# A change to a kernel

A Trainium2 kernel in Tile. Each change is traced through the code before it is run; then its result is given, and at the end why.

## The inputs

From the reference program:

~~~python
D_MODEL = 1024
BATCH = 1
SEQ = 256
DEPTH = 2
CTX_LEN = 256
GRID_W = 64
HEAD_DIM = 64
BRANCH_W = D_MODEL // 2
ATT_HEADS = BRANCH_W // HEAD_DIM
ATT_KV_HEADS = 2
ATT_GROUP = ATT_HEADS // ATT_KV_HEADS
WINDOW = 128
BLOCK = 128
ROPE_BASE = 10000.0
NEG_INF = -1e30
RWKV_HEADS = BRANCH_W // HEAD_DIM
RWKV_W = RWKV_HEADS * HEAD_DIM
W_LORA = 64
A_LORA = 64
G_LORA = 128
DECAY_SCALE = 0.606531
GN_EPS = 64e-5
S5_W = BRANCH_W
S5_GROUP_CH = 16
S5_GROUPS = S5_W // S5_GROUP_CH
S5_STATE = 64
D_FF = 2816
FFN_RES = 0.5
N_BRANCH = 3
N_MOD = 9
ALPHA = (2.0 * DEPTH) ** 0.25
BETA = (8.0 * DEPTH) ** -0.25
LN_EPS = 1e-6
ATT_Q = ATT_HEADS * HEAD_DIM
ATT_KV = ATT_KV_HEADS * HEAD_DIM
ATT_IN = ATT_Q + 2 * ATT_KV
RWKV_IN = 3 * RWKV_W + 2 * W_LORA + A_LORA + G_LORA
N_IN = ATT_IN + RWKV_IN + S5_W + N_BRANCH * D_MODEL
F32 = jnp.float32
kernel_name = 'hybrid_dit_gqa_rwkv7_s5_block'
~~~

The reference program's inputs, by name, type and shape:

~~~text
x: float32 [1, 256, 1024]
c: float32 [1, 1024]
ctx: float32 [1, 256, 1024]
c_ctx: float32 [1024]
w_ada: float32 [2, 1024, 9216]
b_ada: float32 [2, 9216]
ln_g: float32 [2, 3, 1024]
ln_b: float32 [2, 3, 1024]
ffn_w_in: float32 [2, 2, 1024, 5632]
ffn_w_out: float32 [2, 2, 2816, 1024]
w_in: float32 [2, 1024, 6208]
attn_sink: float32 [2, 8]
rwkv_mu: float32 [2, 1856]
rwkv_w0: float32 [2, 2, 512]
rwkv_w2: float32 [2, 2, 64, 512]
rwkv_a0: float32 [2, 512]
rwkv_a2: float32 [2, 64, 512]
rwkv_g2: float32 [2, 128, 512]
rwkv_k_k: float32 [2, 512]
rwkv_k_a: float32 [2, 512]
rwkv_r_k: float32 [2, 8, 64]
rwkv_gn_g: float32 [2, 512]
rwkv_gn_b: float32 [2, 512]
s5_a_re: float32 [2, 2, 32, 64]
s5_a_im: float32 [2, 2, 32, 64]
s5_log_step: float32 [2, 2, 32]
s5_b_re: float32 [2, 32, 64, 16]
s5_b_im: float32 [2, 32, 64, 16]
s5_c_re: float32 [2, 32, 16, 64]
s5_c_im: float32 [2, 32, 16, 64]
s5_d: float32 [2, 512]
s5_glu_w: float32 [2, 512, 512]
s5_glu_b: float32 [2, 512]
branch_proj: float32 [2, 3, 512, 1024]
w_out: float32 [2, 1024, 1024]
~~~

## The kernel

This version passes the check below. Parts that the changes do not touch are left out, as marked.

~~~python
import math
from contextlib import ExitStack, nullcontext
import numpy as np
import concourse.bass as bass
import concourse.tile as tile
from concourse import mybir
from concourse._compat import with_exitstack
F32 = mybir.dt.float32
F32R = mybir.dt.float32r
AF = mybir.ActivationFunctionType
ALU = mybir.AluOpType
PSUM = bass.MemoryType.PSUM
DRAM = bass.MemoryType.DRAM
D = 1024
SEQ = 256
DEPTH = 2
DFF = 2816
NF = DFF // 128
ALPHA = (2.0 * DEPTH) ** 0.25
FFN_RES = 0.5
LN_EPS = 1e-6
P = 128
HIGH = 300
WB, NWA = (3, 3, 3), 5
HELD, NFIRST, AHEAD = 8, 5, 600
EARLY = ("AR", "BK", "bo", "v", "tm", "glo")
class Ctx:
    def __init__(self, ctx, tc):
        self.tc, self.nc = tc, tc.nc
        nc = self.nc
        self.cp = ctx.enter_context(tc.tile_pool(name="consts", bufs=1))
        self.wp = self.pool(ctx, "w")
        self.up = ctx.enter_context(tc.tile_pool(name="u", bufs=16))
        self.tp = ctx.enter_context(tc.tile_pool(name="tiny", bufs=2))
        self.dp = ctx.enter_context(tc.tile_pool(name="dram", bufs=1, space=DRAM))
        self.uid = 0
        self.mm = None
    def pool(self, es, name, bufs=1):
        return es.enter_context(self.tc.tile_pool(name=name, bufs=bufs, reuse_waits="tile"))
    def pools(self, es, name, slots, wbufs=None):
        self.sp = self.pool(es, f"s_{name}", slots)
        self.more_weights(es, name, wbufs)
    def more_weights(self, es, name, bufs):
        self.wps, self.wi = [(self.wp, WB)], 0
        if bufs:
            self.wps.append((self.pool(es, f"w_{name}"), bufs))
    def psum(self, es, name, nacc, nwide=0):
        self.ps = es.enter_context(self.tc.tile_pool(name=f"ps_{name}", bufs=3, space=PSUM, reuse_waits="tile"))
        self.nacc, self.nwide, self.ntmp = nacc, nwide, 8 - nacc - 2 * nwide
    def wide(self):
        return self.ps.tile([P, 2, 512], F32, name=self.n("pw"), tag="pw", bufs=self.nwide)
    def q(self, tag, bufs):
        return self.qp.tile([P, 512], F32, name=self.n(tag), tag=tag, bufs=bufs)
    def s(self, tag, bufs, dtype=F32):
        pool = self.ep if tag in EARLY else self.sp
        return pool.tile([P, 512], dtype, name=self.n(tag), tag=tag, bufs=bufs)
    def late(self, base, tag="late", bufs=12):
        return self.sp.tile([P, 512], F32, name=self.n(base), tag=tag, bufs=bufs)
    def load_x(self, src, after=None):
        nc, xt = self.nc, []
        for i in range(4):
            xt.append([self.late("x") for _ in range(2)])
            if src[i] is not None:
                for h in range(2):
                    nc.sync.dma_start(xt[i][h], src[i][:, h * 512:h * 512 + 512])
        return xt
    def uslot(self, dtype=F32R, base="u"):
        return self.up.tile([P, 512], dtype, name=self.n(base), tag="u")
    def n(self, base):
        self.uid += 1
        return f"{base}_{self.uid}"
    def slot(self, dtype=F32, base="s"):
        return self.sp.tile([P, 512], dtype, name=self.n(base), tag="s")
    def big(self, n, base):
        return self.sp.tile([P, n], F32, name=self.n(base), tag=base, bufs=1)
    def acc(self):
        return self.ps.tile([P, 512], F32, name=self.n("acc"), tag="acc", bufs=self.nacc)
    def tmp(self):
        return self.ps.tile([P, 512], F32, name=self.n("pt"), tag="pt", bufs=self.ntmp)
    def split_w(self, src, ahead=0, held=False):
        with self.tc.high_priority(offset=ahead) if ahead else nullcontext():
            return self.split(src, ahead and self.wi % 2, held)
    def split(self, src, aside, held):
        nc = self.nc
        pool, bufs = self.wps[self.wi % len(self.wps)]
        self.wi += 1
        raw, hi, lo = (self.slot(dt, tag) if held and tag != "wr" else pool.tile([P, 512], dt, name=self.n(tag), tag=tag, bufs=b)
                       for tag, dt, b in zip(("wr", "wh", "wl"), (F32, F32R, F32R), bufs))
        nc.sync.dma_start(raw.rearrange("p (k n) -> p k n", k=src.shape[1]), src)
        nc.scalar.copy(hi, raw)
        (nc.gpsimd if aside else nc.vector).tensor_tensor(lo, raw, hi.bitcast(F32), ALU.subtract)
        return hi, lo
    def columns(self, w, c, n=P, ahead=0):
        v = w.rearrange("(k p) n -> p k n", p=P)
        out, step = [], 512 // n
        for k0 in range(0, v.shape[1], step):
            hi, lo = self.split_w(v[:, k0:k0 + step, c:c + n], ahead)
            out += [(hi[:, i * n:i * n + n], lo[:, i * n:i * n + n]) for i in range(step)]
        return out
    def mm3(self, ps, wh, wl, xh, xl, first, last):
        nc = self.nc
        with self.tc.issue_after(self.mm) if first and self.mm is not None else nullcontext():
            nc.tensor.matmul(ps, wh, xh, start=first, stop=False)
        nc.tensor.matmul(ps, wh, xl, start=False, stop=False)
        i = nc.tensor.matmul(ps, wl, xh, start=False, stop=last)
        if last:
            self.mm = getattr(i, "ins", i)
    def sum(self, ps, ws, xs):
        for i, (w, x) in enumerate(zip(ws, xs)):
            self.mm3(ps, *w, *x, i == 0, i == len(ws) - 1)
    def rsqrt(self, out, var, eps):
        nc = self.nc
        shape = list(out.shape)
        t = self.tp.tile(shape, F32, name=self.n("rs"), tag="rs")
        e = self.tp.tile(shape, F32, name=self.n("re"), tag="re")
        nc.vector.tensor_scalar(t, var, eps, None, ALU.add)
        nc.gpsimd.memset(e, -0.5)
        nc.gpsimd.tensor_tensor(out, t, e, ALU.pow)
def ada(k, w_ada_l, b_ada_l, cond, groups, dst, rows_dram):
    nc = k.nc
    for chunks in groups:
        ps = k.tmp()
        n = len(chunks)
        m = 32 * n
        bt = k.sp.tile([P, 512], F32, name=k.n("mb"), tag="mb", bufs=1)
# ... lines 126 to 128 left out
        for kk in range(8):
            for ci, ch in enumerate(chunks):
                w = k.sp.tile([P, 512], F32, name=k.n("wa"), tag="wa", bufs=NWA)
# ... lines 132 to 135 left out
        rows = bt
# ... lines 137 to 146 left out
def ln_stats(k, halves):
    nc = k.nc
    st = k.tp.tile([P, 2, 6], F32, name=k.n("bs"), tag="bs", bufs=4)
    for i, h in enumerate(halves):
        nc.vector.bn_stats(st[:, i, :], h)
    return ln_aggr(k, st)
def ln_aggr(k, st):
    nc = k.nc
    ag = k.tp.tile([P, 2], F32, name=k.n("ag"), tag="ag", bufs=4)
    nc.vector.bn_aggr(ag, st)
    r = k.tp.tile([P, 1], F32, name=k.n("rstd"), tag="rstd", bufs=4)
    k.rsqrt(r, ag[:, 1:2], LN_EPS)
    return ag, r
class Modulate:
    def __init__(self, k, mods, shift, scale):
        self.k, self.mods, self.shift = k, mods, shift
        self.u = [k.uslot() for _ in range(8)], [k.uslot() for _ in range(8)]
        self.sc1 = k.tp.tile([P, 2, 8], F32, name=k.n("sc1"), tag="sc1")
        k.nc.vector.tensor_scalar(self.sc1, mods[:, :, scale * 8:scale * 8 + 8], 1.0, None, ALU.add)
    def stream(self, s, xt):
        k, nc = self.k, self.k.nc
        nrm = []
        for t in xt:
            ag, r = ln_stats(k, t)
            nb = k.tp.tile([P, 1], F32, name=k.n("nb"), tag="nb", bufs=4)
            nc.vector.scalar_tensor_tensor(nb, ag[:, 0:1], -1.0, r, ALU.mult, ALU.mult)
            nt = [k.slot(base="nrm") for _ in range(2)]
            for h in range(2):
                nc.scalar.activation(nt[h], t[h], AF.Identity, bias=nb, scale=r)
            nrm.append(nt)
        return lambda: self.features(s, nrm)
    def features(self, s, nrm):
        k, nc = self.k, self.k.nc
        sl = slice(s * 256, s * 256 + 256)
        for f in range(8):
# ... lines 182 to 186 left out
            v = k.sp.tile([P, 256], F32, name=k.n("v"), tag="v", bufs=2)
# ... lines 188 to 192 left out
            nc.gpsimd.tensor_tensor(lo, v, hi.bitcast(F32), ALU.subtract)
def bcast_rows(k, src_row, base, halves=(0, 1)):
    out = []
    for h in halves:
        t = k.late(base, *(("gate", 2) if base == "gate" else ()))
        k.nc.scalar.dma_start(t, src_row[h * 512:(h + 1) * 512].rearrange("(o n) -> o n", o=1).broadcast_to([P, 512]))
        out.append(t)
    return out
class Residual:
    def __init__(self, k, xt, gates, g_row, b_row, res):
        self.k, self.xt, self.res = k, xt, res
        self.gates = {(s, h): bcast_rows(k, gates[s], "gate", (h,))[0] for h in range(2) for s in range(len(gates))}
        self.g = bcast_rows(k, g_row, "g_bc")
        self.b = bcast_rows(k, b_row, "b_bc")
        self.st = {}
    def half(self, i, h, ps):
        k, nc = self.k, self.k.nc
        t = k.slot(base="rt")
        nc.vector.scalar_tensor_tensor(t, ps, self.res, self.gates[i // 2, h], ALU.mult, ALU.mult)
        x = self.xt[i][h]
        nc.vector.scalar_tensor_tensor(x, x, ALPHA, t, ALU.mult, ALU.add)
        if i not in self.st:
            self.st[i] = k.tp.tile([P, 2, 6], F32, name=k.n("rbs"), tag="rbs", bufs=6)
        nc.vector.bn_stats(self.st[i][:, h, :], x)
    def finish(self, i):
        k, nc = self.k, self.k.nc
        ag, r = ln_aggr(k, self.st[i])
        for h in range(2):
            x = self.xt[i][h]
            nc.vector.scalar_tensor_tensor(x, x, ag[:, 0:1], self.g[h], ALU.subtract, ALU.mult)
            nc.vector.scalar_tensor_tensor(x, x, r, self.b[h], ALU.mult, ALU.add)
def first_sums(k, w, cols, u, nstream, then):
    k.more_weights(None, None, None)
    sums = [k.acc() for _ in cols]
    for c, ps in zip(cols, sums):
        k.sum(ps[:, :256], k.columns(w, c, ahead=AHEAD), [(h[:, :256], l[:, :256]) for h, l in zip(*u)])
    if then:
        with k.tc.issue_after(k.mm):
            then()
    return sums
def other_sums(k, w, cols, u, sums):
    for c, ps in zip(cols, sums):
        k.sum(ps[:, 256:], k.columns(w, c), [(h[:, 256:], l[:, 256:]) for h, l in zip(*u)])
        yield ps
FFN_COLS = [part * DFF + f * P for f in range(NF) for part in range(2)]
def ffn(k, first, side, before, mods, mrows, base, w1, w2, g_row, b_row, u, close, nstream=2):
    nc = k.nc
    ntok = 256 * nstream
    hh, hl, sums = [], [], {}
    def elementwise(f):
        g, v = (sums.pop(2 * f + part) for part in range(2))
        sg = k.slot(base="sg")
        nc.scalar.activation(sg[:, :ntok], g[:, :ntok], AF.Silu)
        nc.vector.tensor_tensor(sg[:, :ntok], sg[:, :ntok], v[:, :ntok], ALU.mult)
        h_hi, h_lo = k.slot(F32R, "hh"), k.slot(F32R, "hl")
        nc.scalar.copy(h_hi[:, :ntok], sg[:, :ntok])
        nc.gpsimd.tensor_tensor(h_lo[:, :ntok], sg[:, :ntok], h_hi.bitcast(F32)[:, :ntok], ALU.subtract)
        hh.append(h_hi)
        hl.append(h_lo)
        side(f)
    ready = other_sums(k, w1, FFN_COLS, u, first) if nstream > 1 else iter(first)
    for i, c in enumerate(FFN_COLS):
        sums[i] = next(ready) if i < len(first) else drain(gemm_T(k, u, w1, c, ntok))
# ... lines 256 to 266 left out
    def products(ws, h, f, tiles):
        for i in tiles:
            n = count[i, h] = count.get((i, h), 0) + 1
            if n == 1:
                accs[i, h] = k.acc()
            tk, ps = slice(i * P, (i + 1) * P), accs[i, h]
            nc.tensor.matmul(ps, hh[f][:, tk], ws[0], start=n == 1, stop=False)
            nc.tensor.matmul(ps, hh[f][:, tk], ws[1], start=False, stop=False)
            nc.tensor.matmul(ps, hl[f][:, tk], ws[0], start=False, stop=n == nf)
        for i in tiles:
            if count[i, h] == nf:
                r.half(i, h, accs[i, h])
# ... lines 279 to 298 left out
ATT_IN = 768
DECAY = 0.606531
GN_EPS = 64e-5
C = 64
NCH = 8
PF = dict(mu=0, w0=15, a0=23, kk=27, ka=31, rk=35, gg=39, gb=43, d=47, gl=51)
NPF = 55
def load_pf(k, l, a):
    nc = k.nc
    rows = k.tp.tile([NPF, P], F32, name=k.n("pfr"), tag="pfr", bufs=1)
# ... lines 309 to 319 left out
    pf = k.tp.tile([P, NPF + 19], F32, name=k.n("pf"), tag="pf", bufs=2)
# ... lines 321 to 325 left out
def drain(g):
    while True:
        try:
            next(g)
        except StopIteration as e:
            return e.value
def gemm_T(k, u, w, c, tok=512):
    nc = k.nc
    uh, ul = u
    ws = k.columns(w, c)
    ps = k.acc()
    for kk in range(8):
        k.mm3(ps[:, :tok], *ws[kk], uh[kk][:, :tok], ul[kk][:, :tok], kk == 0, kk == 7)
        if kk % 2 and kk < 7:
            yield tok / 400
    return ps
def shift_mix(k, ps, pf, row, ns=2, tag=None):
    nc = k.nc
    zm = k.qp.tile([P, 2, 258], F32, name=k.n("zm"), tag="zm", bufs=1)
    nc.gpsimd.memset(zm[:, :, 0:1], 0.0)
    nc.gpsimd.memset(zm[:, :, 257:258], 0.0)
    p2 = ps.rearrange("p (s t) -> p s t", s=2)[:, :ns]
    nc.scalar.activation(zm[:, :ns, 1:257], p2, AF.Copy, scale=pf[:, NPF + row:NPF + row + 1])
    o = (k.s if tag[0] in ("v", "glo") else k.q)(*tag)
    o2 = o.rearrange("p (s t) -> p s t", s=2)[:, :ns]
    nc.vector.scalar_tensor_tensor(o2, p2, pf[:, row:row + 1], zm[:, :ns, 0:256], ALU.mult, ALU.add)
    nc.gpsimd.tensor_tensor(o2, o2, zm[:, :ns, 2:258], ALU.add)
    return o
class Rwkv:
    def __init__(self, k, l, a, u, w_in, pf, ctx_out):
        self.k, self.l, self.a, self.u, self.w, self.pf, self.ctx_out = k, l, a, u, w_in, pf, ctx_out
        self.ns = 1 + ctx_out
        self.tok = 256 * self.ns
        self.yd = k.dp.tile([512, 512], F32, name=k.n("rwy"), tag=f"rwy{l}")
    def common(self):
        k, nc, u, pf, tok = self.k, self.k.nc, self.u, self.pf, self.tok
        ps = yield from gemm_T(k, u, self.w, ATT_IN + 1536)
        self.wlo = shift_mix(k, ps, pf, 12, tag=("lo", 2))
        nc.scalar.activation(self.wlo, self.wlo, AF.Tanh)
        ps = yield from gemm_T(k, u, self.w, ATT_IN + 1664)
        self.alo = shift_mix(k, ps, pf, 13, tag=("lo", 2))
        ps = yield from gemm_T(k, u, self.w, ATT_IN + 1728, tok)
        self.glo = shift_mix(k, ps, pf, 14, self.ns, tag=("glo", 1))
        nc.scalar.activation(self.glo[:, :tok], self.glo[:, :tok], AF.Sigmoid)
    def col(self, name, i):
        c = PF[name] + i
        return self.pf[:, c:c + 1]
    def prep(self, p, res):
        k, nc, pf, tok, ns = self.k, self.k.nc, self.pf, self.tok, self.ns
        cs = slice(p * P, (p + 1) * P)
        lw = k.qp.tile([P, 2, P], F32, name=k.n("lw"), tag="lw", bufs=2)
# ... lines 377 to 384 left out
        zv = yield from gemm_T(k, self.u, self.w, ATT_IN + 1024 + p * P)
# ... lines 386 to 391 left out
        ss = k.tmp()
        nc.tensor.matmul(ss, k.ones_bd, sq, start=True, stop=True)
        nc.scalar.activation(sq, ss, AF.Sqrt, bias=k.eps12)
        nc.vector.reciprocal(sq, sq)
        nc.vector.tensor_tensor(kk, kk, sq, ALU.mult)
        pa = k.tmp()
        nc.tensor.matmul(pa, lw[:64, 1], self.alo[:64], start=True, stop=True)
        av = k.s("tm", 2)
        nc.scalar.activation(av, pa, AF.Sigmoid, bias=self.col("a0", p))
# ... lines 401 to 406 left out
        nc.vector.scalar_tensor_tensor(t[:, :tok], r[:, :tok], self.col("rk", p), kx[:, :tok], ALU.mult, ALU.mult)
        pb = k.tmp()
        nc.tensor.matmul(pb[:, :tok], k.ones_bd, t[:, :tok], start=True, stop=True)
        bonus = k.s("bo", 2)
        nc.vector.tensor_tensor(bonus[:, :tok], pb[:, :tok], v[:, :tok], ALU.mult)
        AR, BK = [], []
        pc = k.tp.tile([P, 2, NCH], F32, name=k.n("pc"), tag="pc", bufs=2)
        ch = lambda ap: ap.rearrange("p (n c) -> p n c", c=C)
        for d in range(2):
            pw = k.tmp()
            hs = slice(64 * d, 64 * d + 64)
            nc.tensor.matmul(pw, lw[hs, 0], self.wlo[hs], start=True, stop=True)
            sg = k.q("dc", 4)
            nc.scalar.activation(sg, pw, AF.Sigmoid, bias=self.col("w0", 4 * d + p))
# ... lines 421 to 428 left out
            last = cum.rearrange("p (s n c) -> p s n c", s=2, c=C)[:, :, :, C - 1]
            nc.gpsimd.tensor_copy(pc[:, d].rearrange("p (s n) -> p s n", s=2), last if d else last[:, ::-1])
            ar, bk = [None, None], [None, None]
            for st in range(2):
                if d == 0:
                    pos = slice(256, 512) if st == 0 else slice(0, 256)
                    at = pos
                else:
                    pos = slice(0, 256) if st == 0 else slice(256, 512)
                    at = slice(511, 255, -1) if st == 0 else slice(255, None, -1)
                A, B = k.s("AR", 8), k.s("BK", 4)
                A4 = A.rearrange("p (n x c) -> p n x c", x=2, c=C)
                B4 = B.rearrange("p (n x c) -> p n x c", x=2, c=C)
                nc.vector.tensor_tensor(A4[:, :, 0, :], ch(pex[:, pos]), ch(kk[:, at]), ALU.mult)
                if st or self.ctx_out:
                    nc.vector.tensor_tensor(A4[:, :, 1, :], ch(cum[:, pos]), ch(r[:, at]), ALU.mult)
                for h in range(2):
                    rows = slice(64 * h, 64 * h + 64)
                    e = nc.vector if h else nc.gpsimd
                    e.tensor_tensor(B4[rows, :, 1 - h, :], ch(pin[rows, pos]), ch(b[rows, at]), ALU.mult)
                    e.tensor_tensor(B4[rows, :, h, :], ch(pin[rows, pos]), ch(kx[rows, at]), ALU.mult)
                ar[st], bk[st] = A, B
            AR.append(ar)
            BK.append(bk)
            yield
        res.update(AR=AR, BK=BK, pc=pc, v=v, bonus=bonus, p=p)
    def front(self, pr):
        k, nc = self.k, self.k.nc
        AR, BK = pr["AR"], pr["BK"]
        G = [[k.sp.tile([P, 8, 128], F32, name=k.n("G"), tag="G", bufs=8) for _ in range(2)] for _ in range(2)]
        Gv = lambda u, h: G[u // 8][h][:, u % 8]
        for st in range(2):
            gw = 128 if st or self.ctx_out else 64
            for n2 in range(2):
                for h in range(2):
                    rows = slice(64 * h, 64 * h + 64)
                    pg = k.tmp().rearrange("p (x c) -> p x c", c=128)[:, :, :gw]
                    for j in range(4):
                        n, d = 2 * n2 + j // 2, j % 2
                        nc.tensor.matmul(pg[:, j], BK[d][st][rows, n * 128:n * 128 + 128],
                                         AR[d][st][rows, n * 128:n * 128 + gw], start=True, stop=True)
                    nc.vector.tensor_tensor(G[st][h][:, 4 * n2:4 * n2 + 4, :gw], pg,
                                            k.gmask[:, None, :gw].broadcast_to([P, 4, gw]), ALU.mult)
                    yield 1
        sysd = k.dp.tile([2, 16, 64, 64], F32, name=k.n("sysd"), tag="sysd", bufs=2)
        for st in range(2):
            for h in range(2):
                nc.sync.dma_start(sysd[h, 8 * st:8 * st + 8].rearrange("u s t -> s u t"), G[st][1 - h][64 * h:64 * h + 64, :, 0:64])
        A = k.sp.tile([P, 16, 16], F32, name=k.n("sysA"), tag="sysA", bufs=1)
# ... lines 478 to 481 left out
        T = k.sp.tile([P, 2, 16, 16], F32, name=k.n("sysT"), tag="sysT", bufs=1)
        prd = k.sp.tile([P, 225], F32, name=k.n("sysP"), tag="sysP", bufs=1)
        nc.gpsimd.memset(T[:, 0], 0.0)
        nc.gpsimd.memset(T[:, 0].rearrange("p c s -> p (c s)")[:, ::17], 1.0)
        for t in range(1, 16):
            prod = prd[:, :t * t].rearrange("p (c s) -> p c s", c=t)
            nc.vector.tensor_tensor(prod, T[:, 0, :t, :t], A[:, None, :t, t].broadcast_to([P, t, t]), ALU.mult)
            nc.vector.tensor_reduce(T[:, 0, :t, t], prod, mybir.AxisListType.X, ALU.add, negate=True)
            if t % 4 == 0:
                yield 3
# ... lines 492 to 497 left out
        X0 = k.sp.tile([P, 2, 16, C], F32, name=k.n("X0"), tag="X0", bufs=1)
        for h in range(2):
            nc.sync.dma_start(X0[64 * h:64 * h + 64], sysr[:, :, 16 * h:16 * h + 16].rearrange("x s u t -> s x u t"))
        pr.update(G=Gv, X0=X0)
        for _ in range(4):
            yield 2
    def back(self, pr):
        k, nc = self.k, self.k.nc
        BK, Gv, X0 = pr["BK"], pr["G"], pr["X0"]
        BT, Z = [], []
        for st in range(2):
            for n2 in range(2):
                z = k.s("Z", 4)
                for d in range(2):
                    pv = k.tmp()
                    for j in range(2):
                        n = 2 * n2 + j
                        tok = (0 if st else 4) + (3 - n if d else n)
                        for h in range(2):
                            rows = slice(64 * h, 64 * h + 64)
                            o = (2 * j + h) * C
                            nc.tensor.matmul(pv[rows, o:o + C], pr["v"][rows, tok * C:tok * C + C], k.ident[rows, rows],
                                             start=True, stop=True)
                    zv = z.rearrange("p (n d h c) -> p n d h c", n=2, d=2, h=2)
                    p4 = pv[:, :256].rearrange("p (n h c) -> p n h c", n=2, h=2)
                    if d:
                        vt = k.s("X", 5)[:, :256]
                        nc.scalar.copy(vt.rearrange("p (h n c) -> p n h c", n=2, h=2)[0:64, :, 0], p4[0:64, :, 0])
                        nc.scalar.copy(vt.rearrange("p (h n c) -> p n h c", n=2, h=2)[64:128, :, 1], p4[64:128, :, 1])
                        pv = k.tmp()
                        for h in range(2):
                            rows = slice(64 * h, 64 * h + 64)
                            nc.tensor.matmul(pv[rows, h * 128:h * 128 + 128], k.anti[rows], vt[rows, h * 128:h * 128 + 128], start=True, stop=True)
                        p4 = pv[:, :256].rearrange("p (h n c) -> p n h c", n=2, h=2)
                    for h in range(2):
                        rows = slice(64 * h, 64 * h + 64)
                        nc.scalar.copy(zv[rows, :, d, h], p4[rows, :, h])
                    yield 1
                Z.append(z)
            bt = []
            for h in range(2):
                rows = slice(64 * h, 64 * h + 64)
                pb = k.tmp()
                for j in range(8):
                    n, d = j // 2, j % 2
                    nc.tensor.transpose(pb[:, j * C:j * C + C], BK[d][st][rows, n * 128:n * 128 + 128], k.ident[rows, rows])
                t = k.s("BT", 4)
                nc.scalar.copy(t, pb)
                bt.append(t)
                yield 1
            BT.append(bt)
        mb = lambda m: m[:, None, :].broadcast_to([P, 8, C])
        u8 = lambda ap: ap.rearrange("p (u c) -> p u c", c=C)
        X2T = [None, None]
        def mm(lhs, rhs):
            ps = k.tmp()
            for j in range(8):
                for h in range(2):
                    rows = slice(64 * h, 64 * h + 64)
                    nc.tensor.matmul(ps[rows, j * C:(j + 1) * C], lhs(j, h, rows), rhs[rows, j * C:(j + 1) * C],
                                     start=True, stop=True)
            return ps
        def double(st):
            LT = lambda j, h, rows: Gv(8 * st + j, 1 - h)[rows, 0:64]
            of = lambda X: (lambda j, h, rows: X[rows, j * C:(j + 1) * C])
            x0t, x0 = (X0[:, x, 8 * st:8 * st + 8].rearrange("p u c -> p (u c)") for x in range(2))
            ps = mm(LT, x0)
            W0 = k.s("X", 5)
            nc.vector.tensor_tensor(u8(W0), u8(ps), mb(k.m16), ALU.mult)
            yield 2
            ps = mm(of(x0t), W0)
            X1 = k.s("X", 5)
            nc.vector.tensor_tensor(X1, x0, ps, ALU.subtract)
            yield 2
            ps = mm(of(W0), x0t)
            X1T = k.s("X", 5)
            nc.vector.tensor_tensor(X1T, x0t, ps, ALU.subtract)
            ps = mm(LT, X1)
            W1 = k.s("X", 5)
            nc.vector.tensor_tensor(u8(W1), u8(ps), mb(k.m32), ALU.mult)
            yield 2
            ps = mm(of(W1), X1T)
            X2T[st] = k.s("X2", 2)
            nc.vector.tensor_tensor(X2T[st], X1T, ps, ALU.subtract)
            yield 2
        yield from both(double(0), double(1))
        pr.update(BT=BT, Z=Z, T=X2T)
    def chain(self, pr):
        k, nc = self.k, self.k.nc
        AR, G = pr["AR"], pr["G"]
        o = pr["o"] = k.s("o", 1)
        S = None
        for st in range(2):
            out = st == 1 or self.ctx_out
            for n in range(4):
                Z = pr["Z"][2 * st + n // 2].rearrange("p (n d h c) -> p n d h c", n=2, d=2, h=2)[:, n % 2]
                BT = lambda d, h: pr["BT"][st][h][:, (2 * n + d) * C:(2 * n + d) * C + C]
                u0 = 8 * st + 2 * n
                py = k.tmp()
                for d in range(2):
                    for h in range(2):
                        rows, opp = slice(64 * h, 64 * h + 64), slice(64 - 64 * h, 128 - 64 * h)
                        o_ = py[opp, d * C:(d + 1) * C]
                        if S is not None:
                            nc.tensor.matmul(o_, AR[d][st][rows, n * 128:n * 128 + C], S[rows, d * C:(d + 1) * C],
                                             start=True, stop=False)
                        nc.tensor.matmul(o_, G(u0 + d, h)[rows, 0:64], Z[rows, d, h], start=S is None, stop=True)
                yield 1.5
                Y = k.sp.tile([P, 128], F32, name=k.n("Y"), tag="Y", bufs=2)
                nc.scalar.copy(Y, py[:, :128])
                pu = k.tmp()
                for d in range(2):
                    for h in range(2):
                        rows = slice(64 * h, 64 * h + 64)
                        c = (2 * n + d) * C
                        nc.tensor.matmul(pu[rows, d * C:(d + 1) * C], pr["T"][st][rows, c:c + C], Y[rows, d * C:(d + 1) * C],
                                         start=True, stop=True)
                for h in range(2):
                    rows = slice(64 * h, 64 * h + 64)
                    src = pu[rows, :128].rearrange("p (d c) -> p d c", d=2)
                    if h:
                        nc.vector.tensor_scalar(Z[rows, :, 1 - h], src, -1.0, None, ALU.mult)
                    else:
                        nc.scalar.mul(Z[rows, :, 1 - h], src, -1.0)
                yield 1.5
                last = st == 1 and n == 3
                Sn = None
                if not last:
                    pst = k.tmp()
                    for d in range(2):
                        for h in range(2):
                            rows = slice(64 * h, 64 * h + 64)
                            nc.tensor.matmul(pst[rows, d * C:(d + 1) * C], BT(d, h), Z[:, d, h], start=True, stop=True)
                    Sn = k.sp.tile([P, 128], F32, name=k.n("S"), tag="S", bufs=2)
                    add = pst[:, :128]
                    if S is not None:
                        nc.vector.tensor_tensor(Sn, S, add, ALU.add)
                        add = Sn
                    d2 = lambda ap: ap.rearrange("p (d c) -> p d c", d=2)
                    i = 4 * st + n
                    nc.vector.tensor_tensor(d2(Sn), d2(add), pr["pc"][:, :, i:i + 1].broadcast_to([P, 2, C]), ALU.mult)
                if out:
                    po = k.tmp()
                    for d in range(2):
                        for h in range(2):
                            rows = slice(64 * h, 64 * h + 64)
                            o_ = po[rows, d * C:(d + 1) * C]
                            if S is not None:
                                nc.tensor.matmul(o_, S[rows, d * C:(d + 1) * C], AR[d][st][rows, n * 128 + C:n * 128 + 128],
                                                 start=True, stop=False)
                            nc.tensor.matmul(o_, Z[:, d, h], G(u0 + d, h)[:, 64:128], start=S is None, stop=True)
                    for d in range(2):
                        c = ((3 - n if d else n) + (0 if st else 4)) * C
                        src = po[:, d * C:(d + 1) * C]
                        if d:
                            src = src[:, ::-1]
                        if n < 2:
                            nc.scalar.copy(o[:, c:c + C], src)
                        else:
                            nc.vector.tensor_tensor(o[:, c:c + C], o[:, c:c + C], src, ALU.add)
                S = Sn
                yield 1.5
    def finish(self, pr):
        k, nc, p, n = self.k, self.k.nc, pr["p"], self.tok
        o = pr["o"]
        pm = k.tmp()
        nc.tensor.matmul(pm[:, :n], k.ones_bd, o[:, :n], start=True, stop=True)
        dv = k.s("tm", 2)
        nc.vector.scalar_tensor_tensor(dv[:, :n], pm[:, :n], -1.0 / 64, o[:, :n], ALU.mult, ALU.add)
        nc.scalar.activation(o[:, :n], dv[:, :n], AF.Square)
        pv = k.tmp()
        nc.tensor.matmul(pv[:, :n], k.ones_bd, o[:, :n], start=True, stop=True)
        nc.scalar.activation(o[:, :n], pv[:, :n], AF.Sqrt, bias=k.epsgn, scale=1.0 / 64)
        nc.vector.reciprocal(o[:, :n], o[:, :n])
# ... lines 672 to 674 left out
        lg = k.sp.tile([P, P], F32, name=k.n("lg"), tag="lg", bufs=1)
        nc.sync.dma_start(lg, self.a["rwkv_g2"][self.l][:, p * P:(p + 1) * P])
        pg = k.tmp()
        nc.tensor.matmul(pg[:, :n], lg, self.glo[:, :n], start=True, stop=True)
        nc.vector.tensor_tensor(dv[:, :n], dv[:, :n], pg[:, :n], ALU.mult)
        nc.sync.dma_start(self.yd[p * P:(p + 1) * P, :n], dv[:, :n])
    def first(self):
        pr = self.pr = [{} for _ in range(4)]
        yield from self.common()
        yield from self.prep(0, pr[0])
        yield from self.front(pr[0])
        for p in range(2):
            yield from both(self.back(pr[p]), self.prep(p + 1, pr[p + 1]))
            yield from both(self.chain(pr[p]), self.front(pr[p + 1]))
            self.finish(pr[p])
            yield
        yield from both(self.back(pr[2]), self.prep(3, pr[3]))
    def last(self):
        pr = self.pr
        yield from both(self.chain(pr[2]), self.front(pr[3]))
        self.finish(pr[2])
        yield from self.back(pr[3])
        yield from self.chain(pr[3])
        self.finish(pr[3])
        yield
def both(a, b):
    for c in a:
        next(b, None)
        yield c
    yield from b
def split_slot(k, v, n=512):
    nc = k.nc
    hi, lo = k.uslot(), k.uslot()
    nc.scalar.copy(hi[:, :n], v[:, :n])
    nc.gpsimd.tensor_tensor(lo[:, :n], v[:, :n], hi.bitcast(F32)[:, :n], ALU.subtract)
    return hi, lo
def rwkv_consts():
    s = np.arange(128)[:, None] % 64
    t = np.arange(64)[None, :]
    gm = np.concatenate([(s < t), (s <= t)], 1)
    m16 = (s // 32 == t // 32) & (s // 16 % 2 == 1) & (t // 16 % 2 == 0)
    m32 = (s >= 32) & (t < 32)
    ob = (np.arange(128)[:, None] // 64 == np.arange(128)[None, :] // 64)
    anti = s + t == 63
    sm = np.broadcast_to((np.arange(512) % 64 != 0)[None, :], (128, 512))
    return [("ident", np.eye(128)), ("gmask", gm), ("m16", m16), ("m32", m32), ("ones_bd", ob), ("anti", anti), ("scanmask", sm)]
def setup_consts(k, arr, table):
    nc = k.nc
    n = arr.shape[1]
    t = k.cp.tile([P, n], F32, name="cst", tag="cst")
# ... lines 725 to 729 left out
    k.eps12 = k.cp.tile([P, 1], F32, name="eps12", tag="eps12")
    nc.vector.memset(k.eps12, 1e-12)
    k.sysr = [k.dp.tile([2, 64, 32, 64], F32, name=f"sysr{i}", tag=f"sysr{i}") for i in range(2)]
    k.epsgn = k.cp.tile([P, 1], F32, name="epsgn", tag="epsgn")
    nc.vector.memset(k.epsgn, GN_EPS)
L5 = 8
TWO_PI_A = 6.28125
TWO_PI_B = 0.0019350051879882812
TWO_PI_C = 3.019916050561733e-07
RND = 12582912.0
def cmul(nc, e, orr, oi, ar, ai, br, bi, t):
    e.tensor_tensor(orr, ar, br, ALU.mult)
    e.tensor_tensor(t, ai, bi, ALU.mult)
    e.tensor_tensor(orr, orr, t, ALU.subtract)
    e.tensor_tensor(oi, ar, bi, ALU.mult)
    e.tensor_tensor(t, ai, br, ALU.mult)
    e.tensor_tensor(oi, oi, t, ALU.add)
SIN_C = (-0.16666666663883212, 0.008333332769329755, -0.00019841086683807944, 2.75364713121978e-06, -2.4080340105632404e-08)
COS_C = (-0.49999999963991615, 0.04166665936941333, -0.0013888651845764064, 2.4774592409462825e-05, -2.6297764843283154e-07)
EXP_C = (0.5000000013514746, 0.16666666719306192, 0.04166646426204711, 0.008333298345011732, 0.0013933726919490616, 0.0001989938983899484)
def horner(V, out, z, cs):
    V.tensor_scalar(out, z, cs[-1], None, ALU.mult)
    for c in cs[-2::-1]:
        V.scalar_tensor_tensor(out, out, c, z, ALU.add, ALU.mult)
def precise_exp(k, out, x, t1, t2, t3):
    V = k.nc.vector
# ... lines 756 to 767 left out
def s5_tables(k, l, a, res):
    nc = k.nc
    tab = k.dp.tile([P, 32, 5, 128], F32, name=k.n("s5tab"), tag=f"s5tab{l}")
    slot = k.late
    half = lambda base: k.late(base)[:, :256]
    nat = slot("s5n")
    n6 = nat.rearrange("p (x c) -> p x c", c=64)
# ... lines 775 to 778 left out
    dt = k.tp.tile([64, 1], F32, name=k.n("dt"), tag="dt")
# ... lines 780 to 782 left out
    V, G = nc.vector, nc.gpsimd
    s1 = [k.tp.tile([64, 1], F32, name=k.n("dts"), tag=f"dts{i}") for i in range(3)]
# ... lines 785 to 816 left out
    V.tensor_tensor(ci, ci, den, ALU.mult)
    pt = k.tmp()
    for i, q in enumerate((lr, li, cr, ci)):
        for d in range(2):
            r = slice(32 * d, 32 * d + 32)
            nc.tensor.matmul(pt[64 * d:64 * d + 64, i * 32:i * 32 + 32], q[r], k.ident[r, r], start=True, stop=True)
    pwr, pwi, cc = slot("pwr"), slot("pwi"), slot("s5c")
    pr, pi = (t[:, :288].rearrange("p (n g) -> p n g", g=32) for t in (pwr, pwi))
# ... lines 825 to 842 left out
    for x, src in enumerate((pr, pi)):
# ... lines 844 to 853 left out
    for x, src in ((Br, "s5_b_re"), (Bi, "s5_b_im")):
# ... lines 855 to 858 left out
    CT = []
    for src in ("s5_c_re", "s5_c_im"):
# ... lines 861 to 870 left out
    ed = k.dp.tile([32, 16, 240], F32, name=k.n("s5ed"), tag="s5ed")
    def twice(x, g):
        lhs = k.tp.tile([P, 2, 16], F32, name=k.n("s5l"), tag="l", bufs=6)
        G.tensor_copy(lhs, v3(x)[:, g:g + 1].broadcast_to([P, 2, 16]))
        return lhs.rearrange("p x c -> p (x c)")
    sh = [P, 2, 8, 16]
    v4 = lambda x: x.rearrange("p (g t c) -> p g t c", t=8, c=16)
    halves = lambda t: (t[:, :256], t[:, 256:])
# ... lines 879 to 907 left out
    def convolution(g0, wo):
        nci = k.tp.tile([P, 2, 16], F32, name=k.n("nci"), tag="l", bufs=6)
# ... lines 910 to 926 left out
    def transposed(g0, ws):
        pt = k.tmp()
        for i in range(4):
            nc.tensor.transpose(pt[:, i * 128:i * 128 + 128], ws[:, i * 128:i * 128 + 128], k.ident)
        nc.scalar.copy(ws, pt)
        for x in range(2):
            nc.sync.dma_start(tab[:, g0:g0 + 2, 1 + x, :], ws[:, x * 256:x * 256 + 256].rearrange("p (g c) -> p g c", g=2))
# ... lines 934 to 944 left out
    res.update(tab=tab, last=last)
    yield
class S5:
    def __init__(self, k, l):
        self.k, self.l = k, l
        self.ud = k.dp.tile([8, 512, 64], F32, name=k.n("s5u"), tag="s5u", bufs=1)
        self.yd = k.dp.tile([8, 512, 64], F32, name=k.n("s5y"), tag="s5y", bufs=1)
    def put_u(self, q, ps):
        k, nc = self.k, self.k.nc
        s = k.q("st", 2)
        nc.scalar.copy(s.rearrange("p (t j) -> p t j", t=8), ps.rearrange("p (j t) -> p t j", t=8))
        nc.sync.dma_start(self.ud[:, q * 128:q * 128 + 128, :].rearrange("t p j -> p t j"), s.rearrange("p (t j) -> p t j", t=8))
    def drive(self, tab):
        k, nc = self.k, self.k.nc
        U = k.big(2048, "s5U")
# ... lines 960 to 963 left out
        self.X = k.big(4096, "s5X")
        self.x4 = self.X.rearrange("p (x g j) -> p x g j", x=2, j=64)
        for blk in range(4):
            gs = slice(blk * 8, blk * 8 + 8)
            ps = k.wide()
            for x in range(2):
                w = k.qp.tile([P, 1024], F32, name=k.n("s5w"), tag="s5w", bufs=3)
# ... lines 971 to 980 left out
    def states(self):
        k, V, x4 = self.k, self.k.nc.vector, self.x4
        l8 = k.l8[self.l]
        for i in range(1, 64):
            t = k.sp.tile([P, 2, 2, 32], F32, name=k.n("s5st"), tag="s5st", bufs=2)
# ... lines 986 to 992 left out
        for blk in range(4):
            n4 = k.sp.tile([P, 1024], F32, name=k.n("s5N"), tag="s5N", bufs=4).rearrange("p (x g j) -> p x g j", x=2, j=64)
# ... lines 995 to 1002 left out
    def read(self, tab):
        k, nc = self.k, self.k.nc
        Y = self.X[:, :2048]
        for blk in range(4):
# ... lines 1007 to 1009 left out
            for gi in range(8):
                if gi == 0:
                    w = []
                    for i in (0, 3, 4):
                        w.append(k.sp.tile([P, 1024], F32, name=k.n("s5r"), tag="s5r", bufs=4))
# ... lines 1015 to 1057 left out
NEG = -8e30
def att_consts():
    d = np.arange(128)
    R = np.zeros((128, 128), np.float32)
# ... lines 1062 to 1069 left out
    row, col = (t // 64).astype(np.float32), (t % 64).astype(np.float32)
# ... lines 1071 to 1076 left out
class Attention:
    def __init__(self, k, l, a, zd, acst, ctx_out):
        self.k, self.l, self.a, self.zd, self.acst, self.ctx_out = k, l, a, zd, acst, ctx_out
        self.yd = k.dp.tile([512, 512], F32, name=k.n("atty"), tag=f"atty{l}")
    def load(self, i, n=512):
        t = self.k.q("attz", 4)
        self.k.nc.sync.dma_start(t[:, :n], self.zd[i * P:(i + 1) * P, :n])
        return t
    def rope(self, t):
        k, nc, cst = self.k, self.k.nc, self.cst
        q = t[:, :256]
        pr = k.wide()[:, 0, :256]
        nc.tensor.matmul(pr, cst["rot"], q, start=True, stop=True)
        s = k.q("rope", 2)
        nc.vector.tensor_tensor(s[:, :256], pr, cst["sin"], ALU.mult)
        nc.gpsimd.tensor_tensor(q, q, cst["cos"], ALU.mult)
        nc.gpsimd.tensor_tensor(q, q, s[:, :256], ALU.add)
    def run(self):
# ... lines 1095 to 1105 left out
        sk = k.tp.tile([P, 2, 8], F32, name=k.n("sk"), tag="sk")
# ... lines 1107 to 1119 left out
        for p in range(4):
# ... lines 1121 to 1125 left out
            for qt in range(nq):
# ... lines 1127 to 1137 left out
                st = k.tp.tile([P, 4, 2], F32, name=k.n("ast"), tag="ast", bufs=4)
# ... lines 1139 to 1161 left out
            yield
def weave(k, main, filler, ratio, drain=True, ahead=HIGH):
    due = 0.0
    while True:
# ... lines 1166 to 1179 left out
    def __init__(self, k, l, a, gd, tok):
        self.k, self.l, self.a, self.gd, self.tok, self.m = k, l, a, gd, tok, []
    def load(self, yd):
        k = self.k
        for p in range(4):
            t = k.q("yu", 3)
            k.nc.sync.dma_start(t[:, :self.tok], yd[p * P:(p + 1) * P, :self.tok])
            yield t
# ... lines 1188 to 1210 left out
MIX_COLS = [2624 + q * P for q in range(4)] + [i * P for i in (4, 5, 0, 1, 2, 3)]
def mixer(k, first, l, a, u, src, mods, mrows, acst, tab, ctx_out, spill):
# ... lines 1213 to 1216 left out
    zd = k.dp.tile([768, 512], F32, name=k.n("zatt"), tag=f"zatt{l}")
    gd = k.dp.tile([24, P, 512], F32, name=k.n("gates"), tag=f"gates{l}")
# ... lines 1219 to 1222 left out
    def columns():
        ready = other_sums(k, w_in, MIX_COLS, u, first)
        for i, c in enumerate(MIX_COLS):
            n = tok if c < 512 else 512
            ps = next(ready) if i < len(first) else drain(gemm_T(k, u, w_in, c, n))
            if i < 4:
                s5.put_u(i, ps)
                continue
            t = k.q("st", 2)
            nc.vector.tensor_copy(t[:, :n], ps[:, :n])
            nc.sync.dma_start(zd[c:c + P, :n], t[:, :n])
    def gates():
        for i in range(24):
            ps = yield from gemm_T(k, u, w_in, 3136 + i * P, tok)
            t = k.q("st", 2)
            nc.scalar.activation(t[:, :tok], ps[:, :tok], AF.Sigmoid)
            nc.sync.dma_start(gd[i, :, :tok], t[:, :tok])
            yield tok / 400
    def local():
        yield from s5.drive(tab)
        st = s5.states()
        for c in att.run():
            next(st, None)
            next(st, None)
            yield c
        yield from st
        yield from s5.read(tab)
    def project():
        yield from mg.branch(0, mg.load(att.yd))
        ge = s5.gelu(pf)
        yield
        yield from mg.branch(2, s5.glu(a, pf, ge, tok))
# ... lines 1255 to 1274 left out
    with ExitStack() as es:
# ... lines 1276 to 1280 left out
        for t in mg.m:
            hi, lo = (k.sp.tile([P, 512], F32R, name=k.n("mp"), tag="mp", bufs=16) for _ in range(2))
# ... lines 1283 to 1289 left out
        def close(s, x):
            spill(s, x)
            return md.stream(s, x)
# ... lines 1293 to 1295 left out
def full(tc, cst, acst, a, out):
    nc = tc.nc
    with ExitStack() as ctx:
        k = Ctx(ctx, tc)
        k.sums = ctx.enter_context(ExitStack())
        k.psum(k.sums, "ffa0", 5)
        setup_consts(k, cst[0], cst[1])
        with tc.tile_pool(name="zero", bufs=1, reuse_waits="tile") as zp:
            z = zp.tile([P, 2048], F32, name="zero", tag="zero")
# ... lines 1305 to 1307 left out
        k.l8 = [k.cp.tile([P, 2, 2, 32], F32, name=f"l8_{i}", tag=f"l8_{i}") for i in range(DEPTH)]
        cond = k.cp.tile([P, 8, 32], F32, name="cond", tag="cond")
        cr = k.cp.tile([P, 8, 2], F32, name="cr", tag="cr")
# ... lines 1311 to 1314 left out
        mods = [k.cp.tile([P, 2, 72], F32, name=f"mods{i}", tag=f"mods{i}") for i in range(DEPTH)]
        mrows = [k.dp.tile([2, 9 * D], F32, name=f"mrows{i}", tag=f"mrows{i}") for i in range(DEPTH)]
        xd = k.dp.tile([4, P, D], F32, name="xd", tag="xd")
        k.pf = [None] * DEPTH
        tabs = [None] * DEPTH
        def ada_all(l, groups):
            return ada(k, a["w_ada"][l], a["b_ada"][l], cond, groups, mods[l], mrows[l])
        def feats(l):
            k.pf[l] = load_pf(k, l, a)
        A_, B_, C_, D_, E_ = [0, 1, 2, 3], [4, 5, 6, 7], [8, 9, 10, 11], [12, 13, 14, 15], [16, 17]
        FB = ((2, 2, 2), (3, 3, 3))
        xin = [a["x"][0, 0:P], a["x"][0, P:2 * P], a["ctx"][0, 0:P], a["ctx"][0, P:2 * P]]
        xdram = [xd[i] for i in range(4)]
        def spill(s, x):
            for i in range(2):
                for h in range(2):
                    nc.sync.dma_start(xd[2 * s + i][:, h * 512:h * 512 + 512], x[i][h])
# ... lines 1332 to 1348 left out
                def side(f):
                    next(tg, None)
                    next(ag, None)
                    next(ag, None)
                def before(l=l):
                    for _ in ag:
                        pass
                    for _ in tg:
                        pass
                    tabs[l] = res["tab"]
                    with tc.issue_after(getattr(res["last"], "ins", res["last"])):
                        return k.load_x(xdram if l else xin)
                def close(s, x, l=l):
                    if s == 0:
                        close.md = Modulate(k, mods[l], 3, 4)
                    if s == 0 or l < DEPTH - 1:
                        spill(s, x)
                    return close.md.stream(s, x)
# ... lines 1367 to 1374 left out
                def side(f):
                    next(ag, None)
                    next(ag, None)
                def before(l=l):
                    for _ in ag:
                        pass
                    return k.load_x(src)
                def close(s, x, l=l):
                    if l < DEPTH - 1:
                        if s == 0:
                            close.md = Modulate(k, mods[l + 1], 0, 1)
                        spill(s, x)
                        return close.md.stream(s, x)
                    else:
                        for i in range(2):
                            for h in range(2):
                                nc.sync.dma_start(out[i * P:(i + 1) * P, h * 512:h * 512 + 512], x[i][h])
# ... lines 1392 to 1395 left out
_INS = ['x', 'c', 'ctx', 'c_ctx', 'w_ada', 'b_ada', 'ln_g', 'ln_b', 'ffn_w_in', 'ffn_w_out', 'w_in', 'attn_sink',
# ... lines 1397 to 1399 left out
def kernel(**inputs):
# ... lines 1401 to 1405 left out
    def put(name, arr):
        arr = np.ascontiguousarray(arr)
        arrays[f"in_{name}_dram"] = arr
        return nc.dram_tensor(f"in_{name}_dram", arr.shape, mybir.dt.from_np(arr.dtype), kind="ExternalInput").ap()
# ... lines 1410 to 1415 left out
    out = nc.dram_tensor("out_0_dram", (1, SEQ, D), F32, kind="ExternalOutput").ap()
# ... lines 1417 to 1421 left out
~~~

## The check

Each version is built for the chip and then run in the instruction-level simulator with its race detector on. The run must end, and the outputs must be finite and agree with the reference within bounds. A version can fail by a data race, a semaphore race, a deadlock, NaN or inf, wrong values, a read of memory that it has not written, or a refusal by the build. The simulator fills memory that was never written with NaN and refuses most reads of bytes that still belong to an earlier tile. Tile gives a tile its slot at its first write; tiles of one tag take their slots in the order in which the code first writes them, while other ready work may be reordered; a deadlock over slots is found when the kernel is built. The race detector takes semaphore waits and drains, with what follows from them, as order. Queue order serves between TensorE's matmuls and transposes, except in the row-tile case below; on another engine it does not order a compute instruction's write after an earlier compute instruction's read, whatever the distance. It also counts as data races, when nothing orders them, two engines on one PSUM bank and 32-partition quadrant, reads included; two matmuls from different row tiles of one tiling mode into one bank and quadrant; and two Pool instructions in which different Q7 cores both read or both write the same 16 partitions, the cores being counted from each operand's start partition. A wait on an engine's compute instruction covers its earlier compute instructions. Most reads of SBUF or PSUM bytes last written under another tensor's name are refused, padding included.

## Change 1, to the kernel above

~~~diff
--- before.py
+++ after.py
@@ -581,7 +581,46 @@
             nc.vector.tensor_tensor(X2T[st], X1T, ps, ALU.subtract)
             yield 2
         yield from both(double(0), double(1))
-        pr.update(BT=BT, Z=Z, T=X2T)
+        yield from both(self.solve(pr["AR"], Gv, Z, X2T, 0), self.solve(pr["AR"], Gv, Z, X2T, 1))
+        pr.update(BT=BT, Z=Z)
+    def solve(self, AR, G, Z, T, st):
+        k, nc = self.k, self.k.nc
+        halves = [(slice(64 * h, 64 * h + 64), slice(64 - 64 * h, 128 - 64 * h)) for h in range(2)]
+        at = lambda j: slice(j * C, j * C + C)
+        zv = [z.rearrange("p (n d h c) -> p n d h c", n=2, d=2, h=2) for z in Z[2 * st:2 * st + 2]]
+        def batch(operands, out):
+            ps = k.tmp()
+            for j in range(8):
+                for h, (rows, opp) in enumerate(halves):
+                    nc.tensor.matmul(ps[(rows, opp)[out], at(j)], *operands(j, h, rows, opp), start=True, stop=True)
+            return ps
+        alpha = lambda j, rows: AR[j % 2][st][rows, j // 2 * 128:j // 2 * 128 + C]
+        ps = batch(lambda j, h, rows, opp: (alpha(j, rows), k.ident[rows, rows]), 1)
+        a = k.s("X", 5)
+        nc.scalar.copy(a, ps)
+        yield 2
+        ps = batch(lambda j, h, rows, opp: (G(8 * st + j, h)[rows, 0:C], zv[j // 4][rows, j // 2 % 2, j % 2, h]), 1)
+        y = k.s("X", 5)
+        nc.vector.tensor_copy(y, ps)
+        yield 2
+        ps = batch(lambda j, h, rows, opp: (a[opp, at(j)], T[st][opp, at(j)]), 0)
+        for d in range(2):
+            o = AR[d][st].rearrange("p (n x c) -> p n x c", x=2, c=C)[:, :, 0]
+            i = ps.rearrange("p (n d c) -> p n d c", d=2, c=C)[:, :, d]
+            if d:
+                nc.scalar.mul(o, i, -1.0)
+            else:
+                nc.vector.tensor_scalar(o, i, -1.0, None, ALU.mult)
+        yield 2
+        ps = batch(lambda j, h, rows, opp: (T[st][rows, at(j)], y[rows, at(j)]), 0)
+        for n2 in range(2):
+            for h, (rows, opp) in enumerate(halves):
+                i = ps[rows, n2 * 256:n2 * 256 + 256].rearrange("p (n d c) -> p n d c", n=2, c=C)
+                if h:
+                    nc.scalar.mul(zv[n2][rows, :, :, 1 - h], i, -1.0)
+                else:
+                    nc.vector.tensor_scalar(zv[n2][rows, :, :, 1 - h], i, -1.0, None, ALU.mult)
+        yield 2
     def chain(self, pr):
         k, nc = self.k, self.k.nc
         AR, G = pr["AR"], pr["G"]
@@ -593,49 +632,37 @@
                 Z = pr["Z"][2 * st + n // 2].rearrange("p (n d h c) -> p n d h c", n=2, d=2, h=2)[:, n % 2]
                 BT = lambda d, h: pr["BT"][st][h][:, (2 * n + d) * C:(2 * n + d) * C + C]
                 u0 = 8 * st + 2 * n
-                py = k.tmp()
-                for d in range(2):
+                if S is not None:
+                    pu = k.tmp()
                     for h in range(2):
                         rows, opp = slice(64 * h, 64 * h + 64), slice(64 - 64 * h, 128 - 64 * h)
-                        o_ = py[opp, d * C:(d + 1) * C]
-                        if S is not None:
-                            nc.tensor.matmul(o_, AR[d][st][rows, n * 128:n * 128 + C], S[rows, d * C:(d + 1) * C],
-                                             start=True, stop=False)
-                        nc.tensor.matmul(o_, G(u0 + d, h)[rows, 0:64], Z[rows, d, h], start=S is None, stop=True)
-                yield 1.5
-                Y = k.sp.tile([P, 128], F32, name=k.n("Y"), tag="Y", bufs=2)
-                nc.scalar.copy(Y, py[:, :128])
-                pu = k.tmp()
-                for d in range(2):
+                        nc.tensor.matmul(pu[opp, :2 * C], k.ident[opp, opp], Z[opp, :, h], start=True, stop=False)
+                        for d in range(2):
+                            nc.tensor.matmul(pu[opp, d * C:(d + 1) * C], AR[d][st][rows, n * 128:n * 128 + C],
+                                             S[rows, d * C:(d + 1) * C], start=False, stop=d == 1, skip_group_check=True)
                     for h in range(2):
-                        rows = slice(64 * h, 64 * h + 64)
-                        c = (2 * n + d) * C
-                        nc.tensor.matmul(pu[rows, d * C:(d + 1) * C], pr["T"][st][rows, c:c + C], Y[rows, d * C:(d + 1) * C],
-                                         start=True, stop=True)
-                for h in range(2):
-                    rows = slice(64 * h, 64 * h + 64)
-                    src = pu[rows, :128].rearrange("p (d c) -> p d c", d=2)
-                    if h:
-                        nc.vector.tensor_scalar(Z[rows, :, 1 - h], src, -1.0, None, ALU.mult)
-                    else:
-                        nc.scalar.mul(Z[rows, :, 1 - h], src, -1.0)
+                        opp = slice(64 - 64 * h, 128 - 64 * h)
+                        src = pu[opp, :2 * C].rearrange("p (d c) -> p d c", d=2)
+                        if h:
+                            nc.vector.tensor_copy(Z[opp, :, h], src)
+                        else:
+                            nc.scalar.copy(Z[opp, :, h], src)
                 yield 1.5
                 last = st == 1 and n == 3
                 Sn = None
                 if not last:
                     pst = k.tmp()
+                    if S is not None:
+                        nc.tensor.matmul(pst[:, :2 * C], k.ident, S, start=True, stop=False)
                     for d in range(2):
                         for h in range(2):
                             rows = slice(64 * h, 64 * h + 64)
-                            nc.tensor.matmul(pst[rows, d * C:(d + 1) * C], BT(d, h), Z[:, d, h], start=True, stop=True)
+                            nc.tensor.matmul(pst[rows, d * C:(d + 1) * C], BT(d, h), Z[:, d, h], start=S is None,
+                                             stop=S is None or (d, h) == (1, 1), skip_group_check=True)
                     Sn = k.sp.tile([P, 128], F32, name=k.n("S"), tag="S", bufs=2)
-                    add = pst[:, :128]
-                    if S is not None:
-                        nc.vector.tensor_tensor(Sn, S, add, ALU.add)
-                        add = Sn
                     d2 = lambda ap: ap.rearrange("p (d c) -> p d c", d=2)
                     i = 4 * st + n
-                    nc.vector.tensor_tensor(d2(Sn), d2(add), pr["pc"][:, :, i:i + 1].broadcast_to([P, 2, C]), ALU.mult)
+                    nc.vector.tensor_tensor(d2(Sn), d2(pst[:, :2 * C]), pr["pc"][:, :, i:i + 1].broadcast_to([P, 2, C]), ALU.mult)
                 if out:
                     po = k.tmp()
                     for d in range(2):
~~~

### Trace

1. The hunks in the diff's order.
   - `back`: runs `both(self.solve(..., 0), self.solve(..., 1))` after the doublings and drops `T` from `pr`.
   - `solve`: four batches of 16 matmuls, each into one `pt` bank. It takes two `X` tiles per `st`, rewrites the alpha columns of `AR` and writes the U parts of `Z`.
   - `chain`, first part: `py`, `Y` and the T product go. `pu` now takes an identity product of `Z` plus the `AR`·`S` products, and only when `S is not None`.
   - `chain`, state: `pst` takes `S` through `k.ident`, and the vector add goes.

2. Does `solve` index the heads correctly? In `front`, `G` for h=0 has the kx rows at 0:64 and the b rows at 64:128, because `B4[rows, :, h, :]` is kx. `LT` uses `Gv(.., 1 - h)[rows]`, so `T[st]` holds head 1-h in half h.
   - Batch 1 gives `a[opp]` = alpha transposed, for head h.
   - Batch 2 puts G^T v of head h in `y[opp]`, which is the second term of the old `py`.
   - Batch 3 contracts `a[opp]` with `T[opp]`, both head h, into `rows`. Out[key,t] = sum over s of A[key,s]T[s,t]. With -1.0 this is the factor by which S gives U.
   - Batch 4 contracts `T[rows]` with `y[rows]`, both head 1-h, into `rows`, stored in `zv[n2][rows, :, :, 1 - h]`. That matches the old place of U.

   For j=0: n=0, d=0. For j=5: `j // 4`=1, `j // 2 % 2`=0, d=1, so n=2. For j=7: n=3, d=1. The algebra agrees with the old chain.

3. Is `AR` overwritten before its old alpha is needed? `front(pr[p])` ends before `back(pr[p])` starts in `first`, and for p=3 `last` has the same order. Its G matmuls therefore precede the rewrite in the code, and Tile tracks the write after those reads. Batch 1 of the same `st` also comes earlier. The view `[:, :, 0]` is columns n*128 to n*128+63, so the R half stays. For st=0 without `ctx_out`, the unwritten R half is neither read nor touched. This place holds.

4. Can the slots of `X` (5) jam? Under `both`, the writes come in the order a0, a1, y0, y1, four live tiles. The doubling tiles X1, W1 and X1T have all their reads earlier in the code. Batch 3 ends the use of `a`, batch 4 that of `y`, and the next `X` writer is the next `back`. `X2` has two tiles, whose last reads are now earlier. Each `pt` tile is evacuated before the next yield. No cycle shows.

5. Do ScalarE and VectorE collide in the evacuation of batch 3? d=0 is read by VectorE and d=1 by ScalarE, over all 128 partitions of one bank. Tile serializes a same-bank pair of two engines within a tensor, so waits are placed. In batch 4 the halves are also different quadrants, under the same tracking.

6. Row tiles inside the batches. With out=1, operands at 0:64 write 64:128 and operands at 64:128 write 0:64. Batch 3 has operands at `opp` and output at `rows`, again one row tile per half. Batch 4 goes rows to rows. Each bank half is fed by one row tile only, so nothing is wrong here.

7. Row tiles in the new `pu`. The lines are:
   `nc.tensor.matmul(pu[opp, :2 * C], k.ident[opp, opp], Z[opp, :, h], start=True, stop=False)` and then
   `nc.tensor.matmul(pu[opp, d * C:(d + 1) * C], AR[d][st][rows, ...], S[rows, ...], start=False, ...)`.
   The first trip with S is st=0, n=1.
   - h=0: rows = 0:64, opp = 64:128. The identity product has its operands at partitions 64:128, row tile 64, K=64, M=64, output partitions 64:128. The `AR` product for d=0 has its operands at 0:64, row tile 0, K=64, M=64, output partitions 64:128, columns 0:64 of the same bank.
   - h=1: the identity comes from row tile 0 and `AR` from row tile 64, both into partitions 0:64.

   Both instructions use the 64 by 64 tiling mode. They write one bank and the same quadrants from different row tiles, overlapping in the very columns.

8. Does anything order the two? Both are on TensorE, and Tile gives two TensorE instructions queue order only, which does not serve across row tiles. The Trainium skill's PSUM page says that different row tiles may not access one PSUM bank at the same time, that software must synchronise them, and that such writes raise the collision error or give silently wrong sums. A wait of the `AR` product on `Sn` covers VectorE's write of the state; `Sn` was computed from the previous `pst`, whose matmuls precede this identity product, so it says nothing of the identity's completion. No drain or other engine stands between the two lines.

9. Did the old code contain such a pair? Old `py[opp]` took `AR[rows]`/`S[rows]` and `G[rows]`/`Z[rows]`: one row tile per half. `po[rows]` mixes a K=64 product with a K=128 product, which is not a pair of row tiles of one mode. `front` and the transposes in `back` take a separate bank per h. The clash in `pu` is therefore new.

10. The state sum: `pst[:, :2 * C]` from `k.ident` and `S` is K=128, and `BT(d, h)` with `Z[:, d, h]` is K=128 too, so there is one row tile. The identity's `start=True` clears and then sets the bits over all columns, and later products add. For S None, each of four products uses `start=True` on its own columns or quadrants and none accumulates later. The values are right.

11. Remaining: `Z` is read by the identity before `nc.vector.tensor_copy(Z[opp, :, h], src)` rewrites it, an ordinary dependency. Its U part was written in `solve`, also for st=0, n=0, where the correction is skipped. Whether lines 672 to 674 of `finish` use `pr["T"]` is not shown; nothing is concluded from them.

12. Weighing: the arithmetic, slots and first writers agree. The pair in `pu` is unordered on every schedule and is met at the second chunk of the first chain. The forecast is a data race in PSUM between TensorE writes of row tiles 64 and 0.

Verdict before the run: it fails with a data race (chance of passing: 5 in 100).

### Result

The version failed with a data race.

~~~text
PsumBankConflict: PSUM bank conflict (core 0): PE WRITE(pt_1807_8524) and the earlier PE WRITE(pt_1807_8524) both use PSUM bank 6, partitions 64-95, and nothing orders them: the earlier instruction is PE instruction #3967 and engine PE is only synchronized with PE instructions through #3961. PSUM collision: two Tensor Engine matmuls from different row tiles (stationary operands at SBUF partitions 64 and 0, tiling mode 64x64) write the same PSUM bank quadrant (partitions 64-127 and 64-127) without ordering. The PE array runs different row tiles of one tiling mode concurrently; on trn2 this is NRT error 1004 (PSUM_COLLISION) at 4 or more fp32 columns per matmul and silently wrong sums at 1-2 columns.
Prior Instruction I-8525 :  PE Matmult wait:S[Activation_49]>=582 out=[dt.float32@pt_1807_8524_set+32768:[[512, 64], [1, 128]]] in=[dt.float32@Z_1666_7731_set+33024:[[512, 64], [128, 2], [1, 64]], dt.float32@cst_72_set+69696:[[1088, 64], [1, 64]]] start_tensor_calc=True stop_tensor_calc=False tile_size=(64, 64) tile_position=(64, 64) 
Current Instruction I-8526 :  PE Matmult wait:S[DVE_49]>=1154 out=[dt.float32@pt_1807_8524_set+32768:[[512, 64], [1, 64]]] in=[dt.float32@S_1804_8509_set:[[128, 64], [1, 64]], dt.float32@AR_1620_7498_set+128:[[512, 64], [1, 64]]] start_tensor_calc=False stop_tensor_calc=False tile_size=(64, 64) tile_position=(0, 64) 
~~~

## Trying a fix

Steps 7 and 8 found it: instruction I-8525 is the `k.ident[opp, opp]` product, position (64, 64), and I-8526 the `AR` product, position (0, 64), both in `pu` for h=0; h=1 mirrors them. The identity product must leave the 64x64 mode, as `po` already mixes modes.

~~~diff
--- before.py
+++ after.py
@@ -637,5 +637,5 @@
                     for h in range(2):
                         rows, opp = slice(64 * h, 64 * h + 64), slice(64 - 64 * h, 128 - 64 * h)
-                        nc.tensor.matmul(pu[opp, :2 * C], k.ident[opp, opp], Z[opp, :, h], start=True, stop=False)
+                        nc.tensor.matmul(pu[opp, :2 * C], k.ident[:, opp], Z[:, :, h], start=True, stop=False)
                         for d in range(2):
                             nc.tensor.matmul(pu[opp, d * C:(d + 1) * C], AR[d][st][rows, n * 128:n * 128 + C],
~~~

`k.ident[:, opp]` contracts all 128 partitions and still selects `Z[opp, :, h]`, so only the `AR` products remain in 64x64 mode, one row tile per output half. The extra rows of `Z` hold V, which `back` wrote and `po` already reads; finite values times zero add nothing. No slot changes. The remaining risks are the group with `start=False` products and any hidden fault in `pst` or in left-out lines of `finish`; a pass is likely. Chance of passing: 87 in 100.

The patched version stopped with an error in the simulator.

~~~text
RuntimeError: Attempt to read from psum tensor pt_1807_8524 but that data is in the middle of an accumulation group. 
~~~

### A second try, on top of the first

The collision no longer shows; a second fault that it hid does. `pt_1807_8524` is again `pu`, and the message says that it is read while an accumulation group is open. For each `h` the identity product opens 128 columns with `stop=False`. The `AR` product of d=0 adds to columns 0 to 63, and `stop=d == 1` gives it no stop. Columns 64 to 127 receive one, but from a product with `skip_group_check=True`, and the evacuation reads all 128. The change's opening in `pu`, still open at the evacuation, set this off. `pst` has the same slip: one opening over 128 by 128, and its one stop, on the block of (1, 1), comes from a product with `skip_group_check=True`. Every block needs its own start and stop on the same bytes, it seems likely; that is the form that `po` already uses, so the identity products are split per block.

~~~diff
--- before.py
+++ after.py
@@ -637,8 +637,9 @@
                     for h in range(2):
                         rows, opp = slice(64 * h, 64 * h + 64), slice(64 - 64 * h, 128 - 64 * h)
-                        nc.tensor.matmul(pu[opp, :2 * C], k.ident[:, opp], Z[:, :, h], start=True, stop=False)
                         for d in range(2):
-                            nc.tensor.matmul(pu[opp, d * C:(d + 1) * C], AR[d][st][rows, n * 128:n * 128 + C],
-                                             S[rows, d * C:(d + 1) * C], start=False, stop=d == 1, skip_group_check=True)
+                            o_ = pu[opp, d * C:(d + 1) * C]
+                            nc.tensor.matmul(o_, k.ident[:, opp], Z[:, d, h], start=True, stop=False)
+                            nc.tensor.matmul(o_, AR[d][st][rows, n * 128:n * 128 + C], S[rows, d * C:(d + 1) * C],
+                                             start=False, stop=True)
                     for h in range(2):
                         opp = slice(64 - 64 * h, 128 - 64 * h)
@@ -653,11 +654,11 @@
                 if not last:
                     pst = k.tmp()
-                    if S is not None:
-                        nc.tensor.matmul(pst[:, :2 * C], k.ident, S, start=True, stop=False)
                     for d in range(2):
                         for h in range(2):
                             rows = slice(64 * h, 64 * h + 64)
-                            nc.tensor.matmul(pst[rows, d * C:(d + 1) * C], BT(d, h), Z[:, d, h], start=S is None,
-                                             stop=S is None or (d, h) == (1, 1), skip_group_check=True)
+                            o_ = pst[rows, d * C:(d + 1) * C]
+                            if S is not None:
+                                nc.tensor.matmul(o_, k.ident[:, rows], S[:, d * C:(d + 1) * C], start=True, stop=False)
+                            nc.tensor.matmul(o_, BT(d, h), Z[:, d, h], start=S is None, stop=True)
                     Sn = k.sp.tile([P, 128], F32, name=k.n("S"), tag="S", bufs=2)
                     d2 = lambda ap: ap.rearrange("p (d c) -> p d c", d=2)
~~~

Each block of `pu` and `pst` is now opened, added to and closed before the next block's start, as in `po`. A later start clears written-bits of the bank's quadrants but keeps finished data, and no finished block is added to again. The group checks stay fully on. The counts rise to four identity products per sum, with no new tile. Left-out lines and values past this point remain the risk; a pass is expected. Chance of passing: 90 in 100.

The patched version passed the check.

The last run passes, so the collision and the open groups are gone; the patched version was not run on a chip. It cures the fault and keeps the change. It gives up the wide products: four identity products per sum, where `pu` had two and `pst` one. "Every block needs its own start and stop" is not proven: a stop on each narrow product was not tried, and the `pst` hunks were not run alone.

## Why change 1 failed

The case rests on the PSUM page: row tiles of one tiling mode must not write one bank and quadrant unsynchronised, and TensorE queue order is no such order. Before the change each half of `py` and `pu` took its products from one row tile.

The repair is a cure. `k.ident[:, opp]` contracts all 128 partitions, so in `pu` the 64x64 mode is left to the `AR` products, one row tile for each half.

The second fault has another rule, the simulator's: a read is refused while a byte that it covers lies in an open group, and `skip_group_check=True` on the `AR` products did not lift that. The old lines closed each group on the bytes that they had opened.

The row-tile fault is real on trn2: the PSUM page reports error 1004, measured at four or more fp32 columns per matmul, and these write 128 and 64. The open group is a matter of the check: by the same page `last_mm` has no observable effect on hardware, which also allows a synchronised read of a partial sum.

The trace in hindsight. The forecast of a race between row tiles 64 and 0 was right, and steps 7 and 8 decided it. Step 10 reads the starts in `pst` and passes over its stops, and step 7 quotes the `stop=False` of the identity line but leaves out the stop of the `AR` line and its `skip_group_check=True`; the second fault that was reported lay in the group that those lines of `pu` left open. Step 11 left open whether hidden lines of `finish` use `pr["T"]`. The patched version does not supply that key and passes, so they do not. The rewrite of `AR` in step 3, the two engines that evacuate batch 3 in step 5 and all four batches of `solve` remain in it and raise nothing in the simulator. The identity product over all of `pst` was never run to the end.

To carry over. When a matmul is added to an accumulation group in PSUM, here an identity that carries a sum, compare the start partitions of the operands of all matmuls of one tiling mode that write that bank and quadrant. K=64 products from partitions 0 and 64 are different row tiles, and queue order between them does not count. Then, for the simulator, check that before a read no accumulation group is still open on a byte that the read takes in; `skip_group_check=True` on the added products did not lift that here.
